# A change to a kernel

A Trainium2 kernel in Tile for eight cores. Each change is traced through the code before it is run; then its result is given, and at the end why.

## The inputs

From the reference program:

~~~python
D_MODEL = 2048
BATCH = 1
SEQ = 512
DEPTH = 1
N_MIXERS = 4
D_FF = 4 * D_MODEL
EPS = 1e-6
NEG = -1e30
FORCE = 1e30
CONV_WIDTH = 31
NSA_HEADS = 16
NSA_HEAD_DIM = D_MODEL // NSA_HEADS
NSA_KV_GROUPS = 4
NSA_HPG = NSA_HEADS // NSA_KV_GROUPS
CMP_BLOCK = 32
CMP_STRIDE = 16
SEL_BLOCK = 64
SEL_TOPK = 16
WINDOW = 512
NSA_Q_CHUNK = 32
POOL_WINDOWS = (2, 4, 8, 16)
POOL_GROUPS = len(POOL_WINDOWS)
POOL_GROUP_DIM = D_MODEL // POOL_GROUPS
MLA_HEADS = 16
MLA_NOPE_DIM = 128
MLA_ROPE_DIM = 64
MLA_V_DIM = 128
MLA_Q_RANK = 512
MLA_KV_RANK = 256
ROPE_THETA = 10000.0
MLA_Q_CHUNK = 128
N_USES = tuple((DEPTH - m + N_MIXERS - 1) // N_MIXERS for m in range(N_MIXERS))
kernel_name = "hybrid_conv_nsa_pool_mla_trunk"
~~~

The reference program's inputs, by name, type and shape, before any split over the cores:

~~~text
x: bfloat16 [1, 512, 2048]
c: bfloat16 [1, 2048]
ada_w: bfloat16 [1, 2048, 12288]
ada_b: bfloat16 [1, 12288]
norm1_g: bfloat16 [1, 2048]
norm2_g: bfloat16 [1, 2048]
mlp_w1: bfloat16 [1, 2048, 8192]
mlp_w2: bfloat16 [1, 8192, 2048]
final_g: bfloat16 [2048]
conv_w_in: bfloat16 [1, 2048, 4096]
conv_b_in: bfloat16 [1, 4096]
conv_w_dw: bfloat16 [1, 31, 2048]
conv_b_dw: bfloat16 [1, 2048]
conv_ln_g: bfloat16 [1, 2048]
conv_ln_b: bfloat16 [1, 2048]
conv_w_out: bfloat16 [1, 2048, 2048]
conv_b_out: bfloat16 [1, 2048]
nsa_w_q: bfloat16 [0, 2048, 2048]
nsa_w_kv_cmp: bfloat16 [0, 2048, 1024]
nsa_w_kv_slc: bfloat16 [0, 2048, 1024]
nsa_w_kv_win: bfloat16 [0, 2048, 1024]
nsa_cmp_pe: bfloat16 [0, 2, 32, 128]
nsa_cmp_w1: bfloat16 [0, 2, 32, 128, 128]
nsa_cmp_w2: bfloat16 [0, 2, 128, 128]
nsa_w_gate: bfloat16 [0, 2048, 48]
nsa_b_gate: bfloat16 [0, 48]
nsa_w_o: bfloat16 [0, 2048, 2048]
pool_w: bfloat16 [0, 4, 512, 512]
pool_b: bfloat16 [0, 2048]
pool_scale: bfloat16 [0, 2048]
mla_w_dq: bfloat16 [0, 2048, 512]
mla_q_norm_g: bfloat16 [0, 512]
mla_w_uq: bfloat16 [0, 512, 3072]
mla_w_dkv: bfloat16 [0, 2048, 320]
mla_kv_norm_g: bfloat16 [0, 256]
mla_w_uk: bfloat16 [0, 256, 2048]
mla_w_uv: bfloat16 [0, 256, 2048]
mla_w_o: bfloat16 [0, 2048, 2048]
~~~

## The kernel

This version passes the check below.

~~~python
import numpy as np
from ml_dtypes import bfloat16 as BF_NP
import concourse.bass as bass
import concourse.tile as tile
from concourse import mybir
CORES = ("core_a", "core_b", "hbm")
BF = mybir.dt.bfloat16
F32 = mybir.dt.float32
AF = mybir.ActivationFunctionType
OP = mybir.AluOpType
AX = mybir.AxisListType
E = mybir.EngineType
T = 512
TC = 256
NCH = T // TC
EPS = 1e-6
XW = 32 + T + 4
def input_shard_spec():
    s = {}
    s["c"] = (None, CORES)
    s["x"] = (None, None, CORES)
    s["ada_w"] = (None, CORES, None)
    s["norm2_g"] = (None, CORES)
    s["mlp_w1"] = (None, None, CORES)
    s["mlp_w2"] = (None, CORES, None)
    s["final_g"] = (CORES,)
    s["conv_w_dw"] = (None, None, CORES)
    s["conv_b_dw"] = (None, CORES)
    s["conv_ln_g"] = (None, CORES)
    s["conv_ln_b"] = (None, CORES)
    s["conv_w_out"] = (None, None, CORES)
    s["conv_b_out"] = (None, CORES)
    return s
def _table():
    t = np.zeros((128, 192), BF_NP)
    t[:, :128] = np.eye(128)
    for p in range(128):
        t[p, 128 + p % 32] = 1.0
    for j in range(4):
        for m in range(8):
            k = 30 - 4 * m - j
            if k >= 0:
                t[k, 160 + j * 8 + m] = 0.5
    return t
def kernel(tc, ins, outs):
    nc = tc.nc
    out = outs[0]
    x = ins["x"][0]
    sp, act, pool, dve, pe = nc.sync, nc.scalar, nc.gpsimd, nc.vector, nc.tensor
    from contextlib import ExitStack
    es = ExitStack()
    with es:
        sb = es.enter_context(tc.sbuf_pool(name="sb", bufs=1))
        wk = es.enter_context(tc.sbuf_pool(name="wk", bufs=2))
        ps = es.enter_context(tc.psum_pool(name="ps", bufs=4))
        pt = es.enter_context(tc.psum_pool(name="pt", bufs=2))
        es.enter_context(tc.manual_schedule(engines={E.PE, E.Pool, E.SP, E.DVE, E.Activation}))
        def after(later, *earlier):
            for e in earlier:
                tc.add_manual_dep(later.ins, e.ins.name, mybir.DependencyInfo(
                    mybir.DependencyClass.Sync, mybir.DependencyReason.DATA), reason="order of the DMA queues")
        r_ada = sb.tile([128, 2, 8, 16], F32, name="r_ada")
        r_own = sb.tile([128, 8, 4], F32, name="r_own")
        r_sc2 = sb.tile([128, 8, 2], F32, name="r_sc2")
        r_g2 = sb.tile([128, 8, 2], F32, name="r_g2")
        r_ln = [sb.tile([128, 8, 4], F32, name=f"r_ln{c}") for c in range(NCH)]
        r_x = sb.tile([128, 8, 4], F32, name="r_x")
        r_rms = [sb.tile([128, 8, 2], F32, name=f"r_rms{c}") for c in range(NCH)]
        r_vy = [sb.tile([128, 8, 2 * TC], BF, name=f"r_vy{c}") for c in range(NCH)]
        r_zf = [sb.tile([128, 8, 520], BF, name=f"r_zf{c}") for c in range(NCH)]
        r_st = {qb: sb.tile([128, 8, 1 + qb[0] // 3], F32, name=f"r_st{qb[0]}{qb[1]}") for qb in ((0, 0), (1, 0), (2, 0), (3, 0), (4, 0))}
        xg = sb.tile([128, 4, 8, 256], BF, name="xg")
        shared = [xg[:, t] for t in range(4)] + [t[:] for t in r_st.values()] + [r_ada[:], r_x[:], r_sc2[:], r_own[:], r_g2[:]] + [t[:] for g in (r_ln, r_rms, r_vy, r_zf) for t in g]
        cc = es.enter_context(tc.collective(replica_groups=[list(range(8))], shared_outs=shared, sems=42))
        sems = iter(cc.sems)
        def gather(dst, src):
            sem = next(sems)
            n = cc.remote_dma_broadcast_einops(dst, src, remote_sem=sem, repeat="R p f -> S p R f")
            cc.wait_inc(sem, n, acquire=[dst])
        def alltoall(dst, src):
            sem = next(sems)
            n = cc.remote_dma_broadcast_einops(dst, src, remote_sem=sem, rearrange="R p S f -> S p R f")
            cc.wait_inc(sem, n, acquire=[dst])
        ada = ins["ada_w"][0].rearrange("(k p) n -> p k n", p=128)
        adas = {}
        pend = []
        def load(dst, src, gate=None, depth=3):
            ld = sp.dma_start(dst, src)
            if gate is not None:
                after(ld, gate)
            if depth and len(pend) >= depth:
                after(ld, pend[-depth])
            pend.append(ld)
            return ld
        def load_ada(sec, ks=range(2), **kw):
            if sec not in adas:
                adas[sec] = sb.tile([128, 2, 2048], BF, name=f"ada{sec}", tag="ada", bufs=3)
            t = adas[sec]
            for k in ks:
                for h in range(1 if sec < 2 else 2):
                    n = 2048 if sec < 2 else 1024
                    load(t[:, k, h * n:h * n + n], ada[:, k, sec * 2048 + h * n:sec * 2048 + h * n + n], **kw)
        win = sb.tile([128, 16, 2, 256], BF, name="win", tag="win")
        win_d = ins["conv_w_in"][0].rearrange("(k p) (h n) -> p k h n", p=128, h=2)
        def load_win(k0, k1, **kw):
            for h in range(2):
                load(win[:, k0:k1, h, :], win_d[:, k0:k1, h, bass.ds(pid * 256, 256)], **kw)
        tab = nc.inline_tensor(_table(), name="tab")
        cst = sb.tile([128, 192], BF, name="cst")
        ident = cst[:, 0:128]
        vecc = sb.tile([128, 2], BF, name="vecc")
        vec1 = sb.tile([48, 128], BF, name="vec1")
        wd = sb.tile([31, 256], BF, name="wd")
        vec2 = sb.tile([22, 128], BF, name="vec2")
        row2 = lambda a: a.rearrange("(i p) -> i p", p=128)
        xo = sb.tile([128, 4, 256], BF, name="xo")
        act.dma_start(vecc[:], ins["c"][0].rearrange("(k p) -> p k", p=128))
        act.dma_start(cst[:], tab[:, :])
        act.preload_act_table(AF.Silu)
        load_ada(1, depth=0)
        sp.dma_start(xo[:], x.rearrange("(t p) d -> p t d", p=128))
        sp.dma_start(vec1[0:16, :], ins["norm1_g"][0].rearrange("(k p) -> k p", p=128))
        sp.dma_start(vec1[16:48, :], ins["ada_b"][0, 0:4096].rearrange("(k p) -> k p", p=128))
        pool.dma_start(wd[:], ins["conv_w_dw"][0])
        pool.dma_start(vec2[0:2, :], row2(ins["norm2_g"][0]))
        pool.dma_start(vec2[6:8, :], row2(ins["conv_b_dw"][0]))
        pool.dma_start(vec2[8:10, :], row2(ins["conv_ln_g"][0]))
        pool.dma_start(vec2[10:12, :], row2(ins["conv_ln_b"][0]))
        pool.dma_start(vec2[12:14, :], row2(ins["conv_b_out"][0]))
        pid = sp.partition_id()
        ones = sb.tile([128, 1], BF, name="ones")
        dve.memset(ones[:], 1.0 / 2048)
        mhalf = sb.tile([128, 4], F32, name="mhalf")
        dve.memset(mhalf[:], -0.5)
        X = sb.tile([128, 8, XW], BF, name="X", tag="X")
        dve.memset(X[:, :, 0:40], 0.0)
        zero = sb.tile([128, 128], BF, name="zero")
        dve.memset(zero[:], 0.0)
        def warm(n):
            w = pt.tile([128, 128], F32, name="warm", tag="sm")
            for _ in range(n):
                pe.matmul(w[:], zero[:], zero[:], start=True, stop=True)
        xs = sb.tile([128, 4, 2, 128], BF, name="xs")
        def gather_x(t, dep=None):
            sem = next(sems)
            n = cc.remote_dma_broadcast_einops(xg[:, t], xs[:, t].rearrange("p i f -> p (i f)"), remote_sem=sem,
                                               repeat="R p f -> S p R f")
            cc.wait_inc(sem, n, acquire=[xg[:, t]])
        def x_transpose():
            for g in range(2):
                pp = pt.tile([128, 2, 2, 128], BF, name="ppo", tag="tp")
                for t in range(2):
                    for i in range(2):
                        pe.transpose(pp[:, t, i, :], xo[:, 2 * g + t, i * 128:(i + 1) * 128], ident)
                if g == 0:
                    dve.tensor_copy(xs[:, 0], pp[:, 0])
                    done = act.copy(xs[:, 1], pp[:, 1])
                else:
                    dve.tensor_copy(xs[:, 2:4], pp[:])
            return done
        load_win(0, 4, depth=0)
        cs = sb.tile([128, 2], BF, name="cs")
        act.activation(cs[:], vecc[:], AF.Silu)
        def ada_cols(dst, sec, first=True):
            for k in range(2):
                for b in range(16):
                    pe.matmul(dst[:, b:b + 1], adas[sec][:, k, b * 128:(b + 1) * 128], cs[:, k:k + 1],
                              start=first and k == 0 and b == 0, stop=k == 1, skip_group_check=True)
        def mod_gather(slot, sec):
            pm = pt.tile([128, 16], F32, name="pm1", tag="sm")
            ada_cols(pm[:], sec)
            t = wk.tile([128, 16], F32, name="s_ada")
            done = dve.tensor_copy(t[:], pm[:])
            gather(r_ada[:, slot, :, :], t[:])
            return done
        def mod_sum(slot, sec):
            m = sb.tile([128, 16], F32, name=f"mod{sec}")
            dve.tensor_reduce(m[:], r_ada[:, slot, :, :].rearrange("p r f -> p f r"), axis=AX.X, op=OP.add)
            dve.tensor_add(m[:], m[:], v1[:, 16 + 16 * sec:32 + 16 * sec])
            return m
        warm(44)
        mod_gather(0, 1)
        sent = x_transpose()
        gather_x(0)
        gather_x(1)
        p1 = pt.tile([128, 48], BF, name="p1", tag="sm")
        pe.transpose(p1[:], vec1[:], cst[0:48, 0:48])
        v1 = sb.tile([128, 48], F32, name="v1")
        dve.tensor_copy(v1[:], p1[:])
        load_win(4, 8, gate=sent, depth=0)
        load_ada(0, depth=0)
        load_win(8, 12, depth=0)
        sp.dma_start(vec2[2:6, :], ins["conv_b_in"][0].rearrange("(h n) -> h n", h=2)
                     [:, bass.ds(pid * 256, 256)].rearrange("h (i p) -> h i p", p=128))
        sp.dma_start(vec2[14:22, :], ins["ada_b"][0, 4096:].rearrange("(s n) -> s n", s=4)
                     [:, bass.ds(pid * 256, 256)].rearrange("s (i p) -> s i p", p=128))
        load_win(12, 16, depth=0)
        rsb = sb.tile([128, T], F32, name="rsb")
        xoT = sb.tile([128, 2, T], F32, name="xoT")
        a1 = sb.tile([128, 16], F32, name="a1")
        wins = sb.tile([128, 16, 2, 256], BF, name="wins", tag="bigA")
        def scale_win(q):
            for k in range(4 * q, 4 * q + 4):
                if k % 4 == 3:
                    act.activation(wins[:, k], win[:, k], AF.Copy, scale=a1[:, k:k + 1])
                else:
                    dve.tensor_scalar_mul(wins[:, k], win[:, k], a1[:, k:k + 1])
        def start_scale():
            sc1 = mod_sum(0, 1)
            dve.scalar_tensor_tensor(a1[:], sc1[:], 1.0, v1[:, 0:16], OP.add, OP.mult)
        def row_bcast(c, h):
            bc = pt.tile([128, TC], F32, name="bcr", tag="sm")
            for b in range(2):
                bcast(bc[:, b * 128:(b + 1) * 128], h, 2 * c + b)
            act.copy(rsb[:, c * TC:(c + 1) * TC], bc[:])
        def halves(col, n):
            h = wk.tile([128, 2, 4], BF, name="hl")
            dve.tensor_copy(h[:, 0, 0:n], col)
            dve.tensor_sub(h[:, 1, 0:n], col, h[:, 0, 0:n])
            return h
        def bcast(dst, h, b):
            for q in range(2):
                pe.matmul(dst, h[:, q, b:b + 1].broadcast_to([128, 128]), ident, start=q == 0, stop=q == 1)
        wc = sb.tile([128, 64, 32], BF, name="wc")
        def conv_weights():
            pw = pt.tile([128, 64], F32, name="pw", tag="sm")
            for j in range(4):
                for g in range(8):
                    pe.matmul(pw[32 * j:32 * j + 32, 8 * g:8 * g + 8], wd[:, 32 * g:32 * g + 32],
                              cst[0:31, 160 + 8 * j:168 + 8 * j], start=True, stop=True)
            wt = sb.tile([128, 64], F32, name="wt")
            dve.tensor_copy(wt[:], pw[:])
            dve.tensor_tensor(wc[:], cst[:, 128:160].unsqueeze(1).broadcast_to([128, 64, 32]),
                              wt[:].unsqueeze(2).broadcast_to([128, 64, 32]), OP.mult)
        fg = sb.tile([128, 256], BF, name="fg")
        wout = sb.tile([128, 16, 256], BF, name="wout", tag="wout")
        w1 = sb.tile([128, 16, 1024], BF, name="w1")
        w1_d = ins["mlp_w1"][0].rearrange("(k p) n -> p k n", p=128)
        def load_w1(pair, q0, q1, gate=None, **kw):
            for q in range(q0, q1):
                kw["gate"] = gate if q == q0 else None
                load(w1[:, 4 * q:4 * q + 4, pair * 256:pair * 256 + 256],
                     w1_d[:, 4 * q:4 * q + 4, pair * 256:pair * 256 + 256], **kw)
        ain = {}
        def w_in(c, i, ks, b0=0, b1=2):
            first = (c, i) not in ain
            if first:
                ain[c, i] = ps.tile([128, 2, TC], F32, name="acc", tag="mm")
            acc = ain[c, i]
            for k in ks:
                for h in range(2):
                    pe.matmul(acc[:, h, b0 * 128:b1 * 128].rearrange("p (b t) -> p b t", t=128),
                              wins[:, k, h, i * 128:i * 128 + 128],
                              xg[:, 2 * c + b0:2 * c + b1, k // 2, (k % 2) * 128:(k % 2) * 128 + 128],
                              start=first, stop=k == 15, skip_group_check=True)
                    first = False
        v2 = sb.tile([128, 22], F32, name="v2")
        bin_ = sb.tile([128, 4], F32, name="bin_")
        s1 = sb.tile([128, 16], BF, name="s1")
        def c0_bias(i):
            pc = pt.tile([128, 2], F32, name="pc", tag="sm")
            for h in range(2):
                for k in range(16):
                    pe.matmul(pc[:, h:h + 1], win[:, k, h, i * 128:i * 128 + 128], s1[:, k:k + 1],
                              start=k == 0, stop=k == 15)
            return pc
        def bias_use(i, pc):
            dve.tensor_add(bin_[:, i::2], pc[:], v2[:, 2 + i:6:2])
            dve.tensor_scalar_mul(bin_[:, 2 + i:3 + i], bin_[:, 2 + i:3 + i], 0.5)
        def glu_rows(c, i):
            acc = ain[c, i]
            r = rsb[:, c * TC:c * TC + TC]
            g = wk.tile([128, TC], F32, name="gg", tag="x1")
            dve.tensor_mul(g[:], acc[:, 1, :], r)
            v = wk.tile([128, TC], F32, name="gv")
            dve.tensor_mul(v[:], acc[:, 0, :], r)
            return g, v
        def glu_act(c, i, g, v):
            act.activation(g[:], g[:], AF.Tanh, bias=bin_[:, 2 + i:3 + i], scale=0.5)
            (pool if i > c else dve).tensor_scalar_add(v[:], v[:], bin_[:, i:i + 1])
        def glu_u(g, v):
            u = wk.tile([128, TC], BF, name="u")
            dve.scalar_tensor_tensor(u[:], g[:], 1.0, v[:], OP.add, OP.mult)
            return u
        def glu_copy(c, i, u, qs=range(4)):
            for q in qs:
                for j in range(4):
                    c0 = 32 + c * TC + j
                    copy = (dve.tensor_copy, dve.tensor_copy, pool.tensor_copy, act.copy)[j]
                    if j == 2 and q == 3:
                        copy = dve.tensor_copy
                    copy(X[32 * j:32 * j + 32, 4 * i + q, c0:c0 + TC], u[32 * q:32 * q + 32, :])
        vsend = [sb.tile([128, 2, TC], BF, name=f"vsend{c}") for c in range(NCH)]
        u2s = [sb.tile([128, 2, TC], BF, name=f"u2_{c}") for c in range(NCH)]
        sqc = {}
        def conv(c, i):
            if i == 0:
                sqc[c] = wk.tile([128, 2, TC], BF, name="sq")
            cp = ps.tile([128, TC], F32, name="cp", tag="mm")
            for m in range(8):
                for g in range(4):
                    c0 = 32 + c * TC - 4 * m
                    pe.matmul(cp[32 * g:32 * g + 32, :], wc[:, (4 * i + g) * 8 + m, :],
                              X[:, 4 * i + g, c0:c0 + TC], start=m == 0, stop=m == 7,
                              tile_position=(0, 32 * g))
            u2 = u2s[c][:, i, :]
            dve.tensor_scalar_add(u2, cp[:], v2[:, 6 + i:7 + i])
            dve.tensor_mul(sqc[c][:, i, :], u2, u2)
        def ln_stats(c, sq):
            st = pt.tile([128, 4], F32, name="st", tag="sm")
            for f, src in enumerate((u2s[c], sq)):
                for b in range(2):
                    for i in range(2):
                        pe.matmul(st[:, 2 * f + b:2 * f + b + 1], src[:, i, b * 128:(b + 1) * 128], ones[:],
                                  start=i == 0, stop=i == 1)
            ss = wk.tile([128, 4], F32, name="ss")
            done = dve.tensor_copy(ss[:], st[:])
            gather(r_ln[c][:], ss[:])
            return done
        def ln_rows(c):
            t = wk.tile([128, 4], F32, name="lnt")
            dve.tensor_reduce(t[:], r_ln[c][:].rearrange("p r f -> p f r"), axis=AX.X, op=OP.add)
            m2 = wk.tile([128, 2], F32, name="m2")
            dve.tensor_mul(m2[:], t[:, 0:2], t[:, 0:2])
            var = wk.tile([128, 2], F32, name="var")
            dve.scalar_tensor_tensor(var[:], t[:, 2:4], EPS, m2[:], OP.add, OP.subtract)
            rm = wk.tile([128, 4], F32, name="rm")
            pool.tensor_tensor(rm[:, 0:2], var[:], mhalf[:, 0:2], OP.pow)
            return rm, t
        def ln_rows2(rm, t):
            dve.tensor_mul(rm[:, 2:4], rm[:, 0:2], t[:, 0:2])
            return halves(rm[:], 4)
        def ln_bcast(c, rm):
            bc = pt.tile([128, 2, TC], F32, name="bc", tag="tp")
            for f in range(2):
                for b in range(2):
                    bcast(bc[:, f, b * 128:(b + 1) * 128], rm, 2 * f + b)
            return bc
        def ln_silu(c, bc, between=None):
            rv = r_vy[c][:].rearrange("p r (i t) -> p r i t", i=2)
            for i in range(2):
                t1 = wk.tile([128, TC], F32, name="t1", tag="t1")
                dve.tensor_mul(t1[:], u2s[c][:, i, :], bc[:, 0, :])
                t2 = wk.tile([128, TC], F32, name="t2", tag="t2")
                dve.tensor_sub(t2[:], t1[:], bc[:, 1, :])
                if i == 0 and between:
                    between()
                done = act.activation(vsend[c][:, i, :], t2[:], AF.Silu, bias=v2[:, 10 + i:11 + i],
                                      scale=v2[:, 8 + i:9 + i])
                gather(rv[:, :, i, :], vsend[c][:, i, :])
            return done
        own = sb.tile([128, 8], F32, name="own")
        a2 = sb.tile([128, 2], F32, name="a2")
        gb = sb.tile([128, 2], F32, name="gb")
        g2d = sb.tile([128, 2, 128], BF, name="g2d")
        zsend = [sb.tile([128, 2, 260], BF, name=f"zsend{c}") for c in range(NCH)]
        x1b = sb.tile([128, 2, T], BF, name="x1b")
        pms = {}
        def own_part(secs, s):
            if secs[0] == s:
                pms[s] = pt.tile([128, len(secs), 16], F32, name="pm2", tag="sm")
            ada_cols(pms[secs[0]][:, s - secs[0], :], s, s == secs[0])
        def own_send(secs, dst):
            n = len(secs)
            t = sb.tile([128, 8, n, 2], F32, name=f"s_own{secs[0]}")
            done = act.copy(t[:], pms[secs[0]][:].rearrange("p s (r i) -> p r s i", i=2))
            alltoall(dst[:], t[:].rearrange("p r s i -> p r (s i)"))
            return done
        def own_mods(secs, dst):
            for s in secs:
                own_part(secs, s)
            return own_send(secs, dst)
        def own_vectors():
            p2 = pt.tile([128, 64], BF, name="p2", tag="sm")
            pe.transpose(p2[:, 0:22], vec2[:], cst[0:22, 0:22])
            dve.tensor_copy(v2[:], p2[:, 0:22])
        def own_use_g1():
            dve.tensor_reduce(own[:, 0:4], r_own[:].rearrange("p r f -> p f r"), axis=AX.X, op=OP.add)
            dve.tensor_add(own[:, 0:4], own[:, 0:4], v2[:, 14:18])
            dve.tensor_mul(gb[:], own[:, 0:2], v2[:, 12:14])
            for i in range(2):
                dve.tensor_copy(zsend[0][:, i, 256:257], own[:, 2 + i:3 + i])
        def x_own():
            for i in range(2):
                act.activation(xoT[:, i, :].rearrange("p (t f) -> p t f", t=4), xs[:, :, i, :], AF.Identity,
                               bias=gb[:, i:i + 1])
        def own_use_sc2():
            dve.tensor_reduce(own[:, 4:6], r_sc2[:].rearrange("p r f -> p f r"), axis=AX.X, op=OP.add)
            dve.tensor_add(own[:, 4:6], own[:, 4:6], v2[:, 18:20])
            dve.scalar_tensor_tensor(a2[:], own[:, 4:6], 1.0, v2[:, 0:2], OP.add, OP.mult)
        def g2_use():
            o = own[:, 6:8]
            dve.tensor_reduce(o, r_g2[:].rearrange("p r f -> p f r"), axis=AX.X, op=OP.add)
            dve.tensor_add(o, o, v2[:, 20:22])
            for i in range(2):
                dve.tensor_scalar_mul(g2d[:, i, :], ident, own[:, 6 + i:7 + i])
        def z_view(c, i):
            W = 257 - c
            return r_zf[c][:, :, i * 260:i * 260 + W]
        def w_out_acc():
            return [ps.tile([128, TC], F32, name="acco", tag="mm") for _ in range(2)]
        def w_out(c, accs, kk, i):
            rv = r_vy[c][:].rearrange("p r (i t) -> p r i t", i=2)
            for r in range(8):
                pe.matmul(accs[i][:], wout[:, 2 * r + kk, i * 128:(i + 1) * 128], rv[:, r, kk, :],
                          start=kk + r == 0, stop=kk == 1 and r == 7, skip_group_check=True)
        def residual(c, accs, i, sq):
            x1 = wk.tile([128, TC], F32, name="x1", tag="x1")
            tok = slice(c * TC, c * TC + TC)
            dve.scalar_tensor_tensor(x1[:], accs[i][:], own[:, i:i + 1], xoT[:, i, tok], OP.mult, OP.add)
            done = dve.tensor_scalar_mul(zsend[c][:, i, 0:TC], x1[:], a2[:, i:i + 1])
            gather(z_view(c, i), zsend[c][:, i, 0:257 - c])
            act.activation(sq[:, i, :], x1[:], AF.Square)
            act.copy(x1b[:, i, tok], x1[:])
            return done
        def rms_stats(dst, cols):
            n = len(cols)
            st = pt.tile([128, n], F32, name="st2", tag="sm")
            for b, sq in enumerate(cols):
                for i in range(2):
                    pe.matmul(st[:, b:b + 1], sq[:, i, :], ones[:], start=i == 0, stop=i == 1)
            ss = wk.tile([128, n], F32, name=f"ss2{n}")
            done = dve.tensor_copy(ss[:], st[:])
            gather(dst[:], ss[:])
            return done
        def rms_rows(src, n):
            t = wk.tile([128, n], F32, name=f"rmt{n}")
            dve.tensor_reduce(t[:], src[:].rearrange("p r f -> p f r"), axis=AX.X, op=OP.add)
            dve.tensor_scalar_add(t[:], t[:], EPS)
            rm = wk.tile([128, n], F32, name=f"rm2{n}")
            pool.tensor_tensor(rm[:], t[:], mhalf[:, 0:n], OP.pow)
            return rm
        c1 = sb.tile([128, 8], F32, name="c1")
        hidb = sb.tile([128, 8, T], BF, name="hid", tag="win")
        late = []
        def mlp1(c, ms, mid=None):
            W = 257 - c
            accs = [ps.tile([128, 512], F32, name="acc1", tag="mm") for m in ms]
            for i in range(2):
                for m, acc in zip(ms, accs):
                    for r in range(8):
                        pe.matmul(acc[:, 0:W], w1[:, 2 * r + i, m * 128:(m + 1) * 128], z_view(c, i)[:, r, :],
                                  start=i + r == 0, stop=i == 1 and r == 7)
                    if i == 0 and m == ms[0] and mid:
                        mid()
            for m, acc in zip(ms, accs):
                late.append((c, m, acc))
        def mlp1_rows(c, rm):
            rb = wk.tile([128, TC], F32, name="rb", tag="rb")
            bc = pt.tile([128, TC], F32, name="bc2", tag="tp")
            for b in range(2):
                bcast(bc[:, b * 128:(b + 1) * 128], rm, b)
            act.copy(rb[:], bc[:])
            return rb
        def mlp1_evict(rb):
            for c, m, acc in late:
                if c == 0:
                    dve.tensor_copy(c1[:, m:m + 1], acc[:, 256:257])
                t1 = wk.tile([128, TC], F32, name="t1", tag="t1")
                dve.tensor_mul(t1[:], acc[:, 0:TC], rb[:])
                t2 = wk.tile([128, TC], F32, name="t2", tag="t2")
                act.activation(t2[:], t1[:], AF.Relu, bias=c1[:, m:m + 1])
                act.activation(hidb[:, m, c * TC:(c + 1) * TC], t2[:], AF.Square)
            late.clear()
        GR = [(0, 128), (128, 128), (256, 128), (384, 64), (448, 64)]
        def y_view(q):
            t0, n = GR[q]
            c, o = t0 // TC, t0 % TC
            return r_vy[c][:, :, 2 * o:2 * o + 2 * n]
        def f_view(q, b=0):
            if q == 4:
                return r_vy[0][0:64, :, 0:256]
            c, o = GR[q][0] // TC, (GR[q][0] % TC) // 128 + b
            return r_zf[c][0:min(128, GR[q][1]), :, o * 256:o * 256 + 256]
        ysend = {}
        w2 = []
        def mlp2(q, part, hooks={}):
            t0, n = GR[q]
            if part == 0:
                tag, bufs = (("X", 1), ("wout", 1), ("ada", 3), ("ada", 3), ("ada", 3))[q]
                ysend[q] = sb.tile([128, 8, 2, n], BF, name=f"ysend{q}", tag=tag, bufs=bufs)
            i = part
            for s in range(8):
                d = 2 * s + i
                acc = ps.tile([128, n], F32, name="acc2", tag="mm")
                for k in range(8):
                    pe.matmul(acc[:], w2[d // 8][:, k, (d % 8) * 128:(d % 8) * 128 + 128], hidb[:, k, t0:t0 + n],
                              start=k == 0, stop=k == 7)
                (dve.tensor_copy if s % 2 else act.copy)(ysend[q][:, s, i, :], acc[:])
                if s in hooks:
                    hooks[s]()
            alltoall(y_view(q)[:, :, i * n:i * n + n], ysend[q][:, :, i, :])
        x2T = {}
        def reduce_dve(q, i):
            t0, n = GR[q]
            if i == 0:
                x2T[q] = wk.tile([128, 2, 256], BF, name="x2T", tag="u2x", bufs=1)
            ys = wk.tile([128, 256], F32, name="ysum", tag="t1")
            dve.tensor_reduce(ys[:, 0:n], y_view(q)[:, :, i * n:i * n + n].rearrange("p r t -> p t r"),
                              axis=AX.X, op=OP.add)
            dve.scalar_tensor_tensor(x2T[q][:, i, 0:n], ys[:, 0:n], own[:, 6 + i:7 + i], x1b[:, i, t0:t0 + n],
                                     OP.mult, OP.add)
        def finish(q, b, acc, m):
            st = wk.tile([128, 1], F32, name="fst", bufs=4)
            junk = wk.tile([128, 256], BF, name="junk2")
            act.activation(junk[0:m, :], acc, AF.Square, accum_out=st[0:m, :])
            fs = wk.tile([128, 256], BF, name="fs", bufs=3)
            dve.tensor_mul(fs[0:m, :], acc, fg[0:m, :])
            gather(r_st[q, b][0:m, :, :], st[0:m, :])
            gather(f_view(q, b), fs[0:m, :])
        def out_transpose(q):
            t0, n = GR[q]
            for b in range((n + 127) // 128):
                m = min(128, n)
                acc = pt.tile([128, 256], BF, name="accft", tag="tp")
                for i in range(2):
                    pe.transpose(acc[0:m, i * 128:(i + 1) * 128], x2T[q][:, i, b * 128:b * 128 + m], ident)
                finish(q, b, acc[0:m, :], m)
        tail = {}
        def out_sum(q, i):
            t0, n = GR[q]
            acc = pt.tile([128, 128], F32, name="accf", tag="sm" if q == 3 else "tp")
            yv = y_view(q).rearrange("p r (i t) -> p r i t", i=2)
            o = acc[0:n, :]
            pe.matmul(o, x1b[:, i, t0:t0 + n], ident, start=True, stop=False)
            for r in range(8):
                pe.matmul(o, yv[:, r, i, :], g2d[:, i, :], start=False, stop=r == 7)
            if i == 0:
                tail[q] = (wk.tile([128, 2], F32, name="fst2"), wk.tile([128, 256], BF, name="fs", bufs=3))
            st, fs = tail[q]
            junk = wk.tile([128, 256], BF, name="junk2")
            act.activation(junk[0:n, 0:128], o, AF.Square, accum_out=st[0:n, i:i + 1])
            dve.tensor_mul(fs[0:n, i * 128:i * 128 + 128], o, fg[0:n, i * 128:i * 128 + 128])
            if i == 1:
                gather(r_st[q, 0][0:n, :, :], st[0:n, :])
                gather(f_view(q), fs[0:n, :])
        rfs = {}
        def store_rows(q):
            m = GR[q][1]
            t = wk.tile([128, 1], F32, name="fss")
            dve.tensor_reduce(t[0:m, :], r_st[q, 0][0:m, :, :].rearrange("p r o -> p (r o)"), axis=AX.X, op=OP.add)
            dve.tensor_scalar(t[0:m, :], t[0:m, :], 1.0 / 2048, EPS, OP.mult, OP.add)
            rfs[q] = wk.tile([128, 1], F32, name="rf")
            pool.tensor_tensor(rfs[q][0:m, :], t[0:m, :], mhalf[0:m, 0:1], OP.pow)
        def store_mul(q, parts=1):
            t0, m = GR[q]
            o = wk.tile([128, 8, 256], BF, name="o", tag="o")
            w = 8 // parts
            for h in range(parts):
                dve.tensor_scalar_mul(o[0:m, h * w:h * w + w, :], f_view(q)[:, h * w:h * w + w, :], rfs[q][0:m, :])
                sp.dma_start(out[0, t0:t0 + m, h * w * 256:(h * w + w) * 256],
                                             o[0:m, h * w:h * w + w, :].rearrange("p r f -> p (r f)"))
        def store(q):
            store_rows(q)
            store_mul(q)
        Q = [range(4 * q, 4 * q + 4) for q in range(4)]
        sqx = wk.tile([128, 4, 2, 128], BF, name="sqx", tag="o")
        act.activation(sqx[:], xs[:], AF.Square)
        warm(12)
        start_scale()
        scale_win(0)
        rms_stats(r_x, [sqx[:, t] for t in range(4)])
        for b in range(2):
            for i in range(2):
                w_in(0, i, Q[0], b, b + 1)
        scale_win(1)
        conv_weights()
        warm(8)
        for i in range(2):
            w_in(0, i, Q[1])
        sent = mod_gather(1, 0)
        warm(20)
        scale_win(2)
        rt = rms_rows(r_x, 4)
        scale_win(3)
        gather_x(2)
        gather_x(3)
        for q in range(4):
            load(wout[:, 4 * q:4 * q + 4, :], ins["conv_w_out"][0].rearrange("(k p) n -> p k n", p=128)[:, 4 * q:4 * q + 4, :],
                 gate=sent if q == 0 else None, depth=0 if q < 2 else 4)
        load_ada(2, depth=4)
        load_ada(3, depth=4)
        pool.dma_start(fg[:], ins["final_g"][:].partition_broadcast(128))
        own_vectors()
        rs = halves(rt[:], 4)
        for i in range(2):
            w_in(0, i, Q[2])
        sh1 = mod_sum(1, 0)
        dve.tensor_copy(s1[:], sh1[:])
        w_in(0, 0, Q[3])
        row_bcast(0, rs)
        gv00 = glu_rows(0, 0)
        bias_use(0, c0_bias(0))
        glu_act(0, 0, *gv00)
        w_in(0, 1, Q[3])
        gv01 = glu_rows(0, 1)
        u00 = glu_u(*gv00)
        bias_use(1, c0_bias(1))
        glu_act(0, 1, *gv01)
        glu_copy(0, 0, u00)
        w_in(1, 0, range(0, 6))
        glu_copy(0, 1, glu_u(*gv01))
        conv(0, 0)
        w_in(1, 0, range(6, 8))
        conv(0, 1)
        row_bcast(1, rs)
        w_in(1, 0, range(8, 10))
        sent = ln_stats(0, sqc[0])
        load_ada(4, gate=sent, depth=0)
        load_w1(0, 0, 1, depth=0)
        w_in(1, 0, range(10, 16))
        own_part([2, 3], 2)
        lr = ln_rows(0)
        w_in(1, 1, range(0, 4))
        gv10 = glu_rows(1, 0)
        glu_act(1, 0, *gv10)
        rm0 = ln_rows2(*lr)
        u10 = glu_u(*gv10)
        bc0 = ln_bcast(0, rm0)
        own_part([2, 3], 3)
        own_send([2, 3], r_own)
        sent = ln_silu(0, bc0)
        load_w1(0, 1, 2, gate=sent, depth=0)
        w_in(1, 1, range(4, 8))
        glu_copy(1, 0, u10)
        own_use_g1()
        sent = own_mods([4], r_sc2)
        load_w1(0, 2, 4, gate=sent, depth=0)
        load_w1(1, 0, 1, depth=0)
        x_own()
        w_in(1, 1, range(8, 16))
        gv11 = glu_rows(1, 1)
        glu_act(1, 1, *gv11)
        u11 = glu_u(*gv11)
        own_use_sc2()
        glu_copy(1, 1, u11)
        acco = w_out_acc()
        for i in range(2):
            w_out(0, acco, 0, i)
        sqa = wk.tile([128, 2, TC], BF, name="sq")
        for i in range(2):
            w_out(0, acco, 1, i)
            sent = residual(0, acco, i, sqa)
        load_w1(1, 1, 4, gate=sent, depth=0)
        conv(1, 0)
        conv(1, 1)
        rms_stats(r_rms[0], [sqa[:, :, b * 128:b * 128 + 128] for b in range(2)])
        sents = []
        mlp1(0, [0, 1], lambda: sents.append(ln_stats(1, sqc[1])))
        load_w1(2, 0, 4, gate=sents[0])
        rt = rms_rows(r_rms[0], 2)
        lr = ln_rows(1)
        rma = halves(rt[:], 2)
        mlp1(0, [2])
        rba = mlp1_rows(0, rma)
        rm1 = ln_rows2(*lr)
        mlp1_evict(rba)
        bc1 = ln_bcast(1, rm1)
        mlp1_evict(rba)
        sent = ln_silu(1, bc1)
        load_w1(3, 0, 4, gate=sent)
        w2_d = ins["mlp_w2"][0].rearrange("(k p) n -> p k n", p=128)
        for m in (3, 4, 5):
            mlp1(0, [m])
            mlp1_evict(rba)
        acco = w_out_acc()
        for i in range(2):
            w_out(1, acco, 0, i)
        sqb = wk.tile([128, 2, TC], BF, name="sq")
        for i in range(2):
            w_out(1, acco, 1, i)
            residual(1, acco, i, sqb)
        mlp1(0, [6])
        mlp1_evict(rba)
        sent = rms_stats(r_rms[1], [sqb[:, :, b * 128:b * 128 + 128] for b in range(2)])
        load_ada(5, gate=sent)
        for q in range(2):
            t = xg[:].rearrange("p a b f -> p (a b f)").rearrange("p (k n) -> p k n", k=8) if q else sb.tile(
                [128, 8, 1024], BF, name="w2_0", tag="bigA")
            for kk in range(8):
                load(t[:, kk:kk + 1, :], w2_d[:, kk:kk + 1, q * 1024:(q + 1) * 1024])
            w2.append(t)
        mlp1(0, [7])
        mlp1_evict(rba)
        mlp1(1, [0])
        rmb = halves(rms_rows(r_rms[1], 2)[:], 2)
        mlp1(1, [1])
        rbb = mlp1_rows(1, rmb)
        mlp1_evict(rbb)
        for m in range(2, 8):
            mlp1(1, [m])
            mlp1_evict(rbb)
            if m == 5:
                own_mods([5], r_g2)
        g2_use()
        mlp2(0, 0)
        mlp2(0, 1, {4: lambda: reduce_dve(0, 0)})
        mlp2(1, 0, {4: lambda: reduce_dve(0, 1)})
        mlp2(1, 1, {0: lambda: out_transpose(0), 4: lambda: reduce_dve(1, 0)})
        mlp2(2, 0, {0: lambda: store(0), 4: lambda: reduce_dve(1, 1)})
        mlp2(2, 1, {0: lambda: out_transpose(1), 4: lambda: reduce_dve(2, 0)})
        mlp2(3, 0, {0: lambda: store(1), 3: lambda: reduce_dve(2, 1)})
        mlp2(3, 1, {0: lambda: out_transpose(2), 6: lambda: store_rows(2), 7: lambda: out_sum(3, 0)})
        mlp2(4, 0, {1: lambda: store_mul(2), 3: lambda: out_sum(3, 1)})
        mlp2(4, 1, {5: lambda: store_rows(3)})
        store_mul(3)
        out_sum(4, 0)
        out_sum(4, 1)
        store_rows(4)
        store_mul(4, 2)
~~~

## The check

Each version is built for the chip and then run in the instruction-level simulator with its race detector on. The run must end, and the outputs must be finite and agree with the reference within bounds. A version can fail by a data race, a semaphore race, a deadlock, NaN or inf, wrong values, a read of memory that it has not written, or a refusal by the build. The simulator fills memory that was never written with NaN and refuses most reads of bytes that still belong to an earlier tile. Tile gives a tile its slot at its first write; tiles of one tag take their slots in the order in which the code first writes them, while other ready work may be reordered; a deadlock over slots is found when the kernel is built.

## Change 1, to the kernel above

~~~diff
--- before.py
+++ after.py
@@ -14,6 +14,7 @@
 TC = 256
 NCH = T // TC
 EPS = 1e-6
+RMS = 2048 ** -0.5
 XW = 32 + T + 4
 def input_shard_spec():
     s = {}
@@ -71,7 +72,7 @@
         r_st = {qb: sb.tile([128, 8, 1 + qb[0] // 3], F32, name=f"r_st{qb[0]}{qb[1]}") for qb in ((0, 0), (1, 0), (2, 0), (3, 0), (4, 0))}
         xg = sb.tile([128, 4, 8, 256], BF, name="xg")
         shared = [xg[:, t] for t in range(4)] + [t[:] for t in r_st.values()] + [r_ada[:], r_x[:], r_sc2[:], r_own[:], r_g2[:]] + [t[:] for g in (r_ln, r_rms, r_vy, r_zf) for t in g]
-        cc = es.enter_context(tc.collective(replica_groups=[list(range(8))], shared_outs=shared, sems=42))
+        cc = es.enter_context(tc.collective(replica_groups=[list(range(8))], shared_outs=shared, sems=43))
         sems = iter(cc.sems)
         def gather(dst, src):
             sem = next(sems)
@@ -468,10 +469,10 @@
             c, o = t0 // TC, t0 % TC
             return r_vy[c][:, :, 2 * o:2 * o + 2 * n]
         def f_view(q, b=0):
-            if q == 4:
-                return r_vy[0][0:64, :, 0:256]
             c, o = GR[q][0] // TC, (GR[q][0] % TC) // 128 + b
             return r_zf[c][0:min(128, GR[q][1]), :, o * 256:o * 256 + 256]
+        def f_half(i):
+            return r_vy[0][0:64, :, i * 256:i * 256 + 128]
         ysend = {}
         w2 = []
         def mlp2(q, part, hooks={}):
@@ -503,7 +504,7 @@
         def finish(q, b, acc, m):
             st = wk.tile([128, 1], F32, name="fst", bufs=4)
             junk = wk.tile([128, 256], BF, name="junk2")
-            act.activation(junk[0:m, :], acc, AF.Square, accum_out=st[0:m, :])
+            act.activation(junk[0:m, :], acc, AF.Square, scale=RMS, accum_out=st[0:m, :])
             fs = wk.tile([128, 256], BF, name="fs", bufs=3)
             dve.tensor_mul(fs[0:m, :], acc, fg[0:m, :])
             gather(r_st[q, b][0:m, :, :], st[0:m, :])
@@ -529,27 +530,36 @@
                 tail[q] = (wk.tile([128, 2], F32, name="fst2"), wk.tile([128, 256], BF, name="fs", bufs=3))
             st, fs = tail[q]
             junk = wk.tile([128, 256], BF, name="junk2")
-            act.activation(junk[0:n, 0:128], o, AF.Square, accum_out=st[0:n, i:i + 1])
+            act.activation(junk[0:n, 0:128], o, AF.Square, scale=RMS, accum_out=st[0:n, i:i + 1])
             dve.tensor_mul(fs[0:n, i * 128:i * 128 + 128], o, fg[0:n, i * 128:i * 128 + 128])
             if i == 1:
                 gather(r_st[q, 0][0:n, :, :], st[0:n, :])
+            if q == 4:
+                gather(f_half(i), fs[0:n, i * 128:i * 128 + 128])
+            elif i == 1:
                 gather(f_view(q), fs[0:n, :])
         rfs = {}
         def store_rows(q):
             m = GR[q][1]
             t = wk.tile([128, 1], F32, name="fss")
             dve.tensor_reduce(t[0:m, :], r_st[q, 0][0:m, :, :].rearrange("p r o -> p (r o)"), axis=AX.X, op=OP.add)
-            dve.tensor_scalar(t[0:m, :], t[0:m, :], 1.0 / 2048, EPS, OP.mult, OP.add)
             rfs[q] = wk.tile([128, 1], F32, name="rf")
-            pool.tensor_tensor(rfs[q][0:m, :], t[0:m, :], mhalf[0:m, 0:1], OP.pow)
-        def store_mul(q, parts=1):
+            pool.tensor_scalar(rfs[q][0:m, :], t[0:m, :], EPS, -0.5, OP.add, OP.pow)
+        def store_part(q, o, r0, r1):
             t0, m = GR[q]
+            sp.dma_start(out[0, t0:t0 + m, r0 * 256:r1 * 256], o[0:m, r0:r1, :].rearrange("p r f -> p (r f)"))
+        def store_mul(q):
+            m = GR[q][1]
             o = wk.tile([128, 8, 256], BF, name="o", tag="o")
-            w = 8 // parts
-            for h in range(parts):
-                dve.tensor_scalar_mul(o[0:m, h * w:h * w + w, :], f_view(q)[:, h * w:h * w + w, :], rfs[q][0:m, :])
-                sp.dma_start(out[0, t0:t0 + m, h * w * 256:(h * w + w) * 256],
-                                             o[0:m, h * w:h * w + w, :].rearrange("p r f -> p (r f)"))
+            dve.tensor_scalar_mul(o[0:m, :, :], f_view(q), rfs[q][0:m, :])
+            store_part(q, o, 0, 8)
+        def store_last():
+            q, m = 4, 64
+            o = wk.tile([128, 8, 256], BF, name="o", tag="o")
+            dve.tensor_scalar_mul(o[0:m, :, 0:128], f_half(0), rfs[q][0:m, :])
+            for r in (0, 4):
+                dve.tensor_scalar_mul(o[0:m, r:r + 4, 128:256], f_half(1)[:, r:r + 4, :], rfs[q][0:m, :])
+                store_part(q, o, r, r + 4)
         def store(q):
             store_rows(q)
             store_mul(q)
@@ -702,9 +712,9 @@
         mlp2(3, 0, {0: lambda: store(1), 3: lambda: reduce_dve(2, 1)})
         mlp2(3, 1, {0: lambda: out_transpose(2), 6: lambda: store_rows(2), 7: lambda: out_sum(3, 0)})
         mlp2(4, 0, {1: lambda: store_mul(2), 3: lambda: out_sum(3, 1)})
-        mlp2(4, 1, {5: lambda: store_rows(3)})
+        mlp2(4, 1, {3: lambda: store_rows(3)})
         store_mul(3)
         out_sum(4, 0)
         out_sum(4, 1)
         store_rows(4)
-        store_mul(4, 2)
+        store_last()
~~~

### Trace

1. The hunks in order.
 - A module constant `RMS = 2048 ** -0.5`.
 - `sems=42` becomes `sems=43`.
 - `f_view` loses its `q == 4` branch. A new `f_half(i)` names `r_vy[0][0:64, :, i * 256:i * 256 + 128]`.
 - `finish` and `out_sum` give the Square activation `scale=RMS`.
 - `out_sum` sends each 128-column half of group 4 by its own gather into `f_half(i)`. Group 3 keeps one gather into `f_view(3)`.
 - `store_rows` drops the DVE scaling and uses one `pool.tensor_scalar` with add then pow.
 - `store_mul` loses `parts`; `store_part` and `store_last` are new and use tag "o".
 - `store_rows(3)` moves from hook 5 to hook 3 of `mlp2(4, 1)`, and the end calls `store_last()`.

2. Semaphore count: does `next(sems)` run out? Each gather or alltoall takes one.
 - `gather_x` 4, `mod_gather` 2, `rms_stats` 3 (r_x and two r_rms), `ln_stats` 2.
 - `ln_silu` 2 x 2 = 4, `own_send` 3 ([2,3], [4], [5]), `residual` 2 x 2 = 4.
 - `mlp2` 5 x 2 = 10, `finish` 2 each for (0,0), (1,0), (2,0) = 6.
 - `out_sum` for group 3: 2. For group 4 before: 2.
 
 The old total is 42. Group 4 now takes f_half(0), r_st, f_half(1) = 3, so the total is 43, equal to the new argument. No semaphore serves two transfers, so no wait can be met by another transfer's increments.

3. The branches in `out_sum`. For q=3, i=0: neither gather runs (`q == 4` false, `elif i == 1` false). For q=3, i=1: r_st, then `f_view(3)` = r_zf[1][0:64, :, 256:512] from fs[0:64, :]. For q=4, i=0: only f_half(0) from fs[0:64, 0:128]. For q=4, i=1: r_st[4,0] with both columns of st, then f_half(1) from fs[0:64, 128:256]. Every half of fs is written by the `dve.tensor_mul` just above its gather. The second tensor_mul writes columns 128:256 while the first transfer may still read 0:128; these bytes are disjoint.

4. Shapes of the new destinations. f_half(i) is [64, 8, 128] with a row step of 512 elements between ranks; the source is [64, 128]. The `z_view` gather already has this form: [128, 8, W] inside rows of 520 with a [128, W] source. Column ranges are 0:128 and 256:384 of 512, inside r_vy[0], which is in `shared`. The partition is dim 0 in both.

5. Who owns those bytes of r_vy[0] before? `y_view(0)` is columns 0:256 and `y_view(1)` is 256:512. Part i of a group with n=128 is i*128:i*128+128 within it. So f_half(0) covers y(0) part 0, and f_half(1) covers columns 256:384, which is y(1) part 0. The old place for both halves, 0:256, was all of y(0). The second half therefore overwrites a different group's receive buffer. Question: can a peer's write reach a core that has not finished `reduce_dve(1, 0)`?

6. Follow one pair, A sending to B. A's fs half 1 comes from `o`, whose matmuls read `yv[:, r, 1, :]` of y_view(4), for r=0..7. Those reads follow `cc.wait_inc(sem, n, acquire=[dst])` of the alltoall for (4,1), which includes B's share. B sends that share from `ysend[4][:, :, 1, :]`, whose odd slices s=1,3,5,7 are `dve.tensor_copy`. On B's DVE those copies come after `reduce_dve(1, 0)`, at hook 4 of `mlp2(1, 1)`, since DVE is under `manual_schedule` and its queue is strict FIFO by the Trainium skill's TensorE and PSUM pages.

 So B's last read of 256:384 precedes B's send, which precedes A's gather. For half 0 the chain is the same: `reduce_dve(0, 0)` sits at hook 4 of `mlp2(0, 1)`, far before B's copies for (4,0), which A's `out_sum(4, 0)` waits for. Are there later readers of y(1) part 0? `out_transpose(1)` reads x2T, not r_vy; `g2d` sums read only groups 3 and 4, in r_vy[1] columns 256:512. The overwrite is ordered across all pairs.

7. Write after write on the same bytes: A's earlier alltoall into B's slot r=A must have landed. B's reduce waits for that alltoall's full count before reading, and step 6's chain starts from that reduce. This closes as well.

8. Does out_sum(4, 0)'s early send disturb y_view(4)? y_view(4) is r_vy[1][:, :, 384:512]; f_half is in r_vy[0]. No overlap.

9. Arithmetic. `act.activation(..., AF.Square, scale=RMS, accum_out=...)` computes func(scale*in), so each term is x*x/2048. Both producers of `st`, `finish` (groups 0-2) and `out_sum` (3, 4), have the scale. `store_rows`, the only consumer of r_st, drops `1.0 / 2048` and adds EPS after the sum: (sum + EPS) ** -0.5. The same value results. `rms_stats` uses `ones` = 1/2048 and is not touched.

10. Legality of `pool.tensor_scalar(rfs[q][0:m, :], t[0:m, :], EPS, -0.5, OP.add, OP.pow)`. Operands are SBUF F32 [m, 1]; no PSUM, which GpSimd cannot reach. The argument order matches the removed `dve.tensor_scalar(..., 1.0 / 2048, EPS, OP.mult, OP.add)`. The pow op on this engine appears in `pool.tensor_tensor(..., OP.pow)`, and the immediates are plain floats. The Trainium skill does not say whether the two-op form with pow is accepted on Pool, so a little doubt remains here. t is written in 0:m by the DVE reduce before it; the dependence on t is tracked. mhalf is still used elsewhere, within its 4 columns.

11. `store_mul(q)` for q = 0..3: o[0:m] gets all 8 x 256, then `store_part(q, o, 0, 8)` stores columns 0:2048. For q=3, m=64 and f_view(3) has 64 partitions. No call passes `parts` any more, and no call of f_view(4) remains.

12. `store_last`. First, o[0:64, 0:8, 0:128] from f_half(0). For r=0: o[0:64, 0:4, 128:256] from f_half(1)[:, 0:4, :], then a store of ranks 0..3, output columns 0:1024. For r=4: ranks 4..7, columns 1024:2048. All bytes read by each store are written: the low half by the first op, the high half by the loop op. `rfs[4]` exists from `store_rows(4)` just before. Rank r's fs holds its columns with i=0 then i=1, so o[r, 0:128] and o[r, 128:256] match the old f_view(4) layout. The write for r=4 does not touch what the first store reads.

13. Tags. "o" has 2 slots in order sqx, o0, o1, o2, o3, o4: o4 waits for o2's store, issued in `mlp2(4, 0)`, which waits on nothing later. "rf" and "fss" have 2 slots: rf4 follows rf2, last read in `store_mul(2)`, earlier still. "fs" and "fst2" keep their counts.

14. Moving `store_rows(3)` to hook 3: DVE now waits for r_st[3,0] after the s=3 copy of `mlp2(4, 1)`. Every core sends r_st[3,0] in `out_sum(3, 1)` at hook 3 of `mlp2(4, 0)`, which needs only alltoall (3,1). No core's send there depends on `mlp2(4, 1)`, so there is no cycle.

15. Weighing. No count, byte range or order came out wrong. The riskiest new access is the remote write into r_vy[0] columns 256:384 by `gather(f_half(i), ...)`. It is closed by the alltoall at the end of `mlp2(4, 1)`, whose DVE copies follow `reduce_dve(1, 0)`. What is left is the builder's acceptance of add-then-pow on Pool. The forecast is a pass.

Verdict before the run: it passes the check (chance of passing: 90 in 100).

### Result

The version was refused by the build.

~~~text
AssertionError: tensor_scalar on nc.gpsimd: op0=add and op1=pow must each be one of bypass, add, subtract, mult, max, min, is_equal, is_gt, is_ge, is_le, is_lt, the Pool engine's TENSOR_SCALAR op set (neuron-cc: NCC_IXCG966 "Instruction engine check failed (Pool)"; a bit-vector op pair is a Vector-engine-only form there, NCC_IBIR766). not_equal and the bit-vector ops run on nc.vector.tensor_scalar; divide, pow, mod and abs_max on neither engine's tensor_scalar
~~~

## Trying a fix

Step 10 of the trace left this open: it doubted that the two-op form with pow is accepted on Pool. The message settles it for `store_rows`: op0=add is in the Pool `tensor_scalar` set, op1=pow is not, and pow is on neither engine's `tensor_scalar`. The power must go back to `pool.tensor_tensor` with `mhalf`, the EPS add before it.

~~~diff
--- before.py
+++ after.py
@@ -545,5 +545,6 @@
             dve.tensor_reduce(t[0:m, :], r_st[q, 0][0:m, :, :].rearrange("p r o -> p (r o)"), axis=AX.X, op=OP.add)
             rfs[q] = wk.tile([128, 1], F32, name="rf")
-            pool.tensor_scalar(rfs[q][0:m, :], t[0:m, :], EPS, -0.5, OP.add, OP.pow)
+            pool.tensor_scalar_add(t[0:m, :], t[0:m, :], EPS)
+            pool.tensor_tensor(rfs[q][0:m, :], t[0:m, :], mhalf[0:m, 0:1], OP.pow)
         def store_part(q, o, r0, r1):
             t0, m = GR[q]
~~~

Both forms already occur in the passing kernel: `pool.tensor_scalar_add` in `glu_act` and `pool.tensor_tensor` with OP.pow in `rms_rows`. Each lane stays on its own partition, so the in-place add brings no hazard between cores, and `mhalf` has 128 rows. No tile or semaphore is added. What remains is a fault hidden behind the refusal, in the half gathers into r_vy[0] or the count of 43; the trace's steps 2 and 5 to 7 hold there. Chance of passing: 88 in 100.

The patched version passed the check.

The run confirms that the build accepts the add and the power as two Pool instructions; the patched version was not run on a chip. The patch cures the fault. It gives up only the fusion; `RMS` and the half gathers stay. Two wordings go too far: "must go back" (the message excludes pow only on `tensor_scalar`), and "Both forms already occur" (in `glu_act` Pool adds a `bin_` column, not an immediate).

## Why change 1 failed

The rule comes from the message: each op of a Pool `tensor_scalar` has to be in that instruction's own set, whatever another instruction on the engine accepts. Before the change `store_rows` used no Pool `tensor_scalar`. Its `dve.tensor_scalar` used mult and add, and the power was a `tensor_tensor` against `mhalf`, filled with -0.5, a form that this assertion does not govern.

On a chip. The build refuses this version, so no program exists and nothing reaches a chip.

The trace in hindsight. Step 10 took support from "The pow op on this engine appears in `pool.tensor_tensor(..., OP.pow)`", which carries legality from one instruction to another, and from the argument order of a `dve.tensor_scalar` whose ops were mult and add. It did name the two-op form with pow as a doubt, and step 15 named it again as what was left, yet the forecast stayed at 90.

The printed code gave a hint: every power in the passing kernel, in `ln_rows`, `rms_rows` and `store_rows`, is a `tensor_tensor` against the `mhalf` tile, and `store_rows` kept a separate DVE `tensor_scalar` in front of it. Spending a constant tile on -0.5 suggests that an immediate pow was not available. The op list itself comes from the message.

Step 2's recount holds: 42 before, 43 after. The reuse of `r_vy[0]` in steps 5 to 7, the scaling by `RMS` in step 9 and the early `store_rows(3)` of step 14 stay in the patched version, which passed. Step 14's "needs only alltoall (3,1)" is too narrow: the `r_st` send also carries column 0 of `st`, which `out_sum(3, 0)` makes from alltoall (3,0). Neither alltoall depends on `mlp2(4, 1)`, so the step's conclusion stands.

To carry over. When a change puts an ALU op into a `tensor_scalar`, check each op against the set of that instruction on that engine: pow is accepted as `pool.tensor_tensor` here, and by the message it is on neither engine's `tensor_scalar`.
